# A change to a kernel

A Trainium2 kernel in Tile. Each change is traced through the code before it is run; then its result is given, and at the end why.

## The inputs

From the reference program:

~~~python
D_MODEL = 2048
BATCH = 1
SEQ = 256
DEPTH = 1
HEAD_DIM = 128
N_HEADS_TOTAL = D_MODEL // HEAD_DIM
N_HEADS_MOBA = N_HEADS_TOTAL // 2
N_HEADS_SB = N_HEADS_TOTAL - N_HEADS_MOBA
W_MOBA = N_HEADS_MOBA * HEAD_DIM
W_SB = N_HEADS_SB * HEAD_DIM
D_MIX = W_MOBA + W_SB
D_FF = -(-8 * D_MODEL // (3 * 256)) * 256
MOBA_BLOCK = 256
MOBA_TOPK = 3
MOBA_Q_CHUNK = 32
SB_Q_BLOCK = 128
ROPE_THETA = 500000.0
ROT_DIM = HEAD_DIM // 4
RMS_EPS = 1e-6
FFN_RES_SCALE = 0.5
kernel_name = "hybrid_moba_stickbreaking_macaron_block"
_drawn_inputs = setup_inputs
def setup_inputs(seed: int = 0) -> dict:
    key = jax.random.key(seed)
    ks = jax.random.split(key, 20)
    def w(k, shape, fan_in):
        return jax.random.normal(k, shape, jnp.float32) * (fan_in ** -0.5)
    def gain(k, n):
        return 1.0 + 0.02 * jax.random.normal(k, (DEPTH, n), jnp.float32)
    return {
        "x": jax.random.normal(ks[0], (BATCH, SEQ, D_MODEL), jnp.float32),
        "ffn1_pre_g": gain(ks[1], D_MODEL),
        "ffn1_w_gate": w(ks[2], (DEPTH, D_MODEL, D_FF), D_MODEL),
        "ffn1_w_up": w(ks[3], (DEPTH, D_MODEL, D_FF), D_MODEL),
        "ffn1_w_down": w(ks[4], (DEPTH, D_FF, D_MODEL), D_FF),
        "ffn1_post_g": gain(ks[5], D_MODEL),
        "mix_pre_g": gain(ks[6], D_MODEL),
        "w_in": w(ks[7], (DEPTH, D_MODEL, 3 * D_MIX), D_MODEL),
        "moba_out_g": gain(ks[8], W_MOBA),
        "sb_out_g": gain(ks[9], W_SB),
        "w_out": w(ks[10], (DEPTH, D_MIX, D_MODEL), D_MIX),
        "mix_post_g": gain(ks[11], D_MODEL),
        "ffn2_pre_g": gain(ks[12], D_MODEL),
        "ffn2_w_gate": w(ks[13], (DEPTH, D_MODEL, D_FF), D_MODEL),
        "ffn2_w_up": w(ks[14], (DEPTH, D_MODEL, D_FF), D_MODEL),
        "ffn2_w_down": w(ks[15], (DEPTH, D_FF, D_MODEL), D_FF),
        "ffn2_post_g": gain(ks[16], D_MODEL),
    }
def setup_inputs(seed=0):
    import zlib
    import numpy as np
    out = dict(_drawn_inputs(seed))
    spreads = {}
    factors = {'ffn1_pre_g': 3.313,
     'ffn1_post_g': 4.795,
     'mix_pre_g': 2.767,
     'moba_out_g': 24.58,
     'sb_out_g': 23.548,
     'mix_post_g': 11.931,
     'ffn2_pre_g': 20.59,
     'ffn2_post_g': 36.637}
    for name, (base, spread) in spreads.items():
        noise = np.random.default_rng([zlib.crc32(name.encode()), seed]).standard_normal(out[name].shape)
        drawn = base * np.exp(spread * noise) if base else spread * noise
        out[name] = __import__('jax').numpy.asarray(drawn.astype(out[name].dtype))
    for name, factor in factors.items():
        out[name] = (out[name] * factor).astype(out[name].dtype)
    return out
~~~

## The kernel

This version passes the check below. Parts that the changes do not touch are left out, as marked.

~~~python
from collections import deque
from contextlib import ExitStack
import numpy as np
import concourse.bass as bass
import concourse.tile as tile
from concourse import mybir
from concourse._compat import with_exitstack
F32 = mybir.dt.float32
F32R = mybir.dt.float32r
I32 = mybir.dt.int32
AF = mybir.ActivationFunctionType
ALU = mybir.AluOpType
AX = mybir.AxisListType
P = 128
T = 256
NT = T // P
D = 2048
KD = D // P
FF = 5632
KF = FF // P
HD = 128
NH = 8
CH = 512
NC = D // CH
ROT = 32
THETA = 500000.0
EPS = 1e-6
NEG = -1.0e30
RSQRT0 = float(0x5F3759DF)
SCALE = HD ** -0.5
G_MIXPRE, G_F2PRE, G_MOBA, G_SB, G_END = 0, 16, 32, 40, 48
M_TRI, M_NEGD, M_NEGS, M_COS, M_SIN, M_END = 0, 128, 512, 896, 1152, 1408
def constants():
# ... lines 34 to 43 left out
    ang = (np.arange(T, dtype=np.float32)[:, None] * freq.astype(np.float32)[None, :]).T
    cos, sin = np.cos(ang), np.sin(ang)
    m[:ROT, M_COS:M_COS + T] = np.concatenate([cos, cos])
    m[:ROT, M_SIN:M_SIN + T] = np.concatenate([-sin, sin])
    return c, m
class Weights:
    RAW, PARTS, WIDTH = 3, 3, 1024
    def __init__(self, nc, pool):
        self.nc, self.pool = nc, pool
        self.blocks, self.raw, self.pieces, self.parts = [], {}, [], {}
        self.loaded = self.split = 0
    def add(self, w, k0, nk, c0, cols):
        b = len(self.blocks)
        src = w[k0 * P:(k0 + nk) * P, c0:c0 + cols].rearrange("(k p) f -> p k f", p=P)
        self.blocks.append((src, nk, cols))
        step = self.WIDTH // cols
        ids = []
        for k in range(0, nk, step):
            ids.append(len(self.pieces))
            self.pieces.append((b, k, min(step, nk - k), cols))
        return ids
    def load_to(self, i):
        while self.loaded <= min(i, len(self.blocks) - 1):
            src, nk, cols = self.blocks[self.loaded]
            t = self.pool.tile([P, nk, cols], F32, tag="raw", name=f"raw{self.loaded}", bufs=self.RAW)
# ... lines 69 to 86 stand in the diff
        return self.parts.pop(i)
@with_exitstack
def hybrid_layer(ctx: ExitStack, tc: tile.TileContext, a):
    nc = tc.nc
    const = ctx.enter_context(tc.tile_pool(name="const", bufs=1))
    big = ctx.enter_context(tc.tile_pool(name="big", bufs=1))
    wpool = ctx.enter_context(tc.tile_pool(name="wpool", bufs=2))
    tmp = ctx.enter_context(tc.tile_pool(name="tmp", bufs=2))
    psum = ctx.enter_context(tc.tile_pool(name="psum", bufs=8, space=bass.MemoryType.PSUM))
    def bank(name):
        return psum.tile([P, 512], F32, tag="ps", name=name)
    W = Weights(nc, wpool)
    todo = deque()
    def step(n=1):
        for _ in range(min(n, len(todo))):
            todo.popleft()()
    plan = {}
    def plan_ffn(n):
        wg, wu, wd = (a[f"ffn{n}_w_{x}"] for x in ("gate", "up", "down"))
        for fp in range(KF // 2):
            c0 = fp * 2 * P
            if fp == 0:
                plan["gu", n, fp] = []
                for c in range(4):
                    for j, w in ((0, wg), (1, wu)):
                        plan["gu", n, fp] += [(j, 4 * c, i) for i in W.add(w, 4 * c, 4, c0, 2 * P)]
            else:
                plan["gu", n, fp] = [
                    (j, 8 * b + 4 * s, i) for j, w in ((0, wg), (1, wu)) for b in range(2)
                    for s, i in enumerate(W.add(w, 8 * b, 8, c0, 2 * P))
                ]
        for half in range(2):
            plan["down", n, half] = [i for b in range(KF // 2) for i in W.add(wd, 2 * b, 2, half * 1024, 1024)]
    def plan_mix():
        for g in (1, 0):
            b0 = g * 3 * NH
            for half in range(2):
                plan["v", g, half] = [
                    (4 * b + 2 * s, i) for b in range(4)
                    for s, i in enumerate(W.add(a["w_in"], 4 * b, 4, (b0 + 2 * NH) * P + half * 512, 512))
                ]
            for hp in range(NH // 2):
                for j in range(2):
                    c0 = (b0 + j * NH + 2 * hp) * P
# ... lines 131 to 139 stand in the diff
    nc.scalar.preload_act_table(AF.Silu)
    ident = const.tile([P, P], F32, name="ident")
    graw1 = tmp.tile([KD, P], F32, tag="acc", name="graw1")
    graw = tmp.tile([G_END, P], F32, tag="acc", name="graw")
    xn = const.tile([P, NT, D], F32, name="xn")
    xv = a["x"].rearrange("(t p) d -> p t d", p=P)
    def load_x(c, t):
        nc.sync.dma_start(xn[:, t, c * CH:(c + 1) * CH], xv[:, t, c * CH:(c + 1) * CH])
    load_x(0, 0)
    nc.scalar.dma_start(ident, a["ident"])
    nc.scalar.dma_start(graw1, a["ffn1_pre_g"].rearrange("o (k p) -> (o k) p", p=P))
    W.load_to(0)
    load_x(0, 1)
    W.load_to(1)
    load_x(1, 0)
    load_x(1, 1)
    W.load_to(2)
    for c in (2, 3):
        for t in range(NT):
            load_x(c, t)
    for off, name in ((G_MIXPRE, "mix_pre_g"), (G_F2PRE, "ffn2_pre_g"), (G_MOBA, "moba_out_g"), (G_SB, "sb_out_g")):
        g = a[name].rearrange("o (k p) -> (o k) p", p=P)
        nc.gpsimd.dma_start(graw[off:off + g.shape[0], :], g)
    G1 = const.tile([P, KD], F32, name="G1")
    G = const.tile([P, G_END], F32, name="G")
    ones = const.tile([P, P], F32, name="ones")
    nc.vector.memset(ones, 1.0)
    def turn_gains(dst, src, n):
        gp = bank("gp")
        nc.tensor.transpose(gp[:, :n], src, ident[:n, :n])
        nc.vector.tensor_copy(dst, gp[:, :n])
    def row_gain(name, factor=1.0):
        g = a[name]
        t = const.tile([P, D], F32, tag="rows", name=f"r_{name}")
        nc.gpsimd.dma_start(t, bass.AP(tensor=g.tensor, offset=g.offset, ap=[[0, P], [1, D]]))
        if factor != 1.0:
            nc.gpsimd.tensor_scalar_mul(t, t, factor)
        return t
    order = ExitStack()
    def ordered():
        order.enter_context(tc.manual_schedule(engines={nc.tensor.engine, nc.vector.engine, nc.scalar.engine, nc.gpsimd.engine}))
    def run_all(steps):
        for f in steps:
            f()
    def weave(xs, ys):
        for m in range(max(len(xs), len(ys))):
            run_all(xs[m:m + 1])
            run_all(ys[m:m + 1])
    def rsqrt(v, s):
        h, u, y = (s[:, j:j + 1] for j in range(3))
        more = [
            lambda: nc.vector.tensor_scalar(u, y, y, h, op0=ALU.mult, op1=ALU.mult),
            lambda: nc.vector.scalar_tensor_tensor(y, u, 1.5, y, op0=ALU.add, op1=ALU.mult),
        ]
        return y, [
            lambda: nc.vector.tensor_scalar(y.bitcast(I32), v.bitcast(I32), -0.5, RSQRT0, op0=ALU.mult, op1=ALU.add),
            lambda: nc.vector.tensor_scalar_mul(h, v, -0.5),
        ] + more * 3
    class RowSq:
        def __init__(self, name):
            self.name = name
            self.ss = tmp.tile([P, NT, NC], F32, tag="ssq", name=f"ssq_{name}")
        def add(self, t, c, src):
            d = tmp.tile([P, CH], F32, tag="sq", name="sqd", bufs=1)
            nc.scalar.activation(d, src, AF.Square, accum_out=self.ss[:, t, c:c + 1])
        def rstd(self, t):
            s = tmp.tile([P, 6], F32, tag="st", name=f"rs_{self.name}{t}", bufs=6)
            tot, base, v = (s[:, j:j + 1] for j in (3, 4, 5))
            y, steps = rsqrt(v, s)
            return y, [
                lambda: nc.vector.reduce_sum(tot, self.ss[:, t, :NC - 1], axis=AX.X),
                lambda: nc.vector.tensor_scalar(base, tot, 1.0 / D, EPS, op0=ALU.mult, op1=ALU.add),
            ], [
                lambda: nc.vector.tensor_scalar(v, self.ss[:, t, NC - 1:], 1.0 / D, base, op0=ALU.mult, op1=ALU.add),
            ] + steps
    class FeatSq:
        def __init__(self, name):
            self.name, self.n = name, 0
            self.acc = tmp.tile([P, T], F32, tag="acc", name=f"acc_{name}")
        def add(self, src):
            if self.n == 0:
                nc.scalar.activation(self.acc, src, AF.Square)
            else:
                sq = tmp.tile([P, T], F32, tag="right", name="sqf")
                nc.scalar.activation(sq, src, AF.Square)
                nc.gpsimd.tensor_add(self.acc, self.acc, sq)
            self.n += 1
        def rstd(self, n):
            ps = bank(f"ss_{self.name}")
            z = []
            for t in range(NT):
                nc.tensor.matmul(ps[:, t:t + 1], self.acc[:, t * P:(t + 1) * P], ones[:, 0:1], start=True, stop=True)
            steps = []
            for t in range(NT):
                s = tmp.tile([P, 6], F32, tag="st", name=f"rs_{self.name}{t}", bufs=6)
                nc.vector.tensor_scalar(s[:, 4:5], ps[:, t:t + 1], 1.0 / n, EPS, op0=ALU.mult, op1=ALU.add)
                y, more = rsqrt(s[:, 4:5], s)
                z.append(y)
# ... lines 238 to 243 stand in the diff
            lambda: nc.vector.scalar_tensor_tensor(
                dst[:, 1, :], src, gain, dst[:, 0, :].bitcast(F32), op0=ALU.mult, op1=ALU.subtract),
        )
    class Pre:
        def __init__(self, tag, gains, name, post=None):
            self.tag = tag
            self.xg = big.tile([P, KD, 2, T], F32R, tag=tag, name=f"xg_{name}")
            self.gains, self.name, self.post = gains, name, post
            self.sq = RowSq(f"pre_{name}")
            self.ready = set()
        def update(self, c, t, eng=None):
# ... lines 255 to 265 stand in the diff
                self.update(c, t)
            his, los = [], []
            for b in range(2):
                ks = range(4 * c + 2 * b, 4 * c + 2 * b + 2)
                ps = bank(f"xt_{self.name}{c}{b}")
                for j, k in enumerate(ks):
                    for h, t in enumerate(ts):
                        nc.tensor.transpose(ps[:, (w * j + h) * P:(w * j + h + 1) * P], xn[:, t, k * P:(k + 1) * P], ident)
                for j, k in enumerate(ks):
                    dst = self.xg[:, k, :, slice(ts[0] * P, (ts[-1] + 1) * P)]
                    hi, lo = split_rows(dst, ps[:, w * j * P:w * (j + 1) * P], self.gains[:, k:k + 1])
                    his.append(hi)
                    los.append(lo)
            return his, los
        def group(self, c, ts=(0, 1)):
            for steps in self.turn(c, ts):
                run_all(steps)
        def squares(self, c):
            for t in range(NT):
                self.sq.add(t, c, xn[:, t, c * CH:(c + 1) * CH])
        def columns(self):
            self.z = []
            for t in range(NT):
                z, before, after = self.sq.rstd(t)
# ... lines 290 to 300 stand in the diff
            k = k0 + j
            x = xs(k)
            for f, p in enumerate(ps):
                wh, wl = (w[:, j, f * P:(f + 1) * P] for w in (hi, lo))
                if only is None:
                    nc.tensor.matmul(p, wh, x, start=k == 0, stop=False)
                else:
                    sl = slice(only * P, (only + 1) * P)
                    p2 = p.rearrange("p (s t) -> p s t", s=2)
# ... lines 310 to 330 stand in the diff
                k, part = parts[m]
                mm_tok(ps[t], part, 0, x_of(k), t, k == 0, k == n - 1)
            end(ps, mm, ids[n - 1])
        else:
# ... lines 335 to 368 stand in the diff
        nc.scalar.copy(t, ps[:, T:])
        s = tmp.tile([P, T], F32, tag=tag, name=tag)
        nc.vector.tensor_add(s, ps[:, :T], t)
        return s
    class Post:
        def __init__(self, name, fg):
            self.fg, self.sq = fg, RowSq(f"post_{name}")
# ... lines 376 to 395 stand in the diff
            big.tile([P, m, 2, T], F32R, tag=tag, name=f"h{tag}{n}") for m, tag in zip((16, 16, 8, 4), tags)
        ]
        h_of = lambda ft: hparts[ft // 16][:, ft % 16] if ft < 40 else hparts[3][:, ft - 40]
        xs = lambda k: pre.xg[:, k]
        def gate(ps, g):
            def run():
                s = join(ps, "g")
                nc.vector.tensor_mul(s, s, pre.R)
                nc.scalar.activation(s, s, AF.Silu)
                g.append(s)
            return run
        def up(ps, g, ft):
            def run():
                u = join(ps, "u")
                nc.vector.tensor_mul(u, u, pre.R)
                nc.vector.tensor_mul(u, u, g[0])
                d = h_of(ft)
                nc.scalar.copy(d[:, 0, :], u)
# ... lines 414 to 445 stand in the diff
            pre.columns()
            todo.append(pre.spread)
        for fp in range(KF // 2):
            ps = [[bank(f"p0{n}_{fp}_{f}") for f in range(2)], None]
            ids = plan["gu", n, fp]
            if (n, fp) == (1, 2):
                turn_gains(G, graw, G_END)
            if fp == 0:
                ps[1] = [bank(f"p1{n}_{fp}_{f}") for f in range(2)]
                first_pair(ps, ids)
            else:
                for j, k0, i in ids:
                    ps[j] = ps[j] or [bank(f"p1{n}_{fp}_{f}") for f in range(2)]
                    mm_feat(ps[j], k0, W.get(i), xs)
                    step()
                    if fp == 1:
                        step()
            for f in range(2):
                g = []
                todo.append(gate(ps[0][f], g))
# ... lines 466 to 480 stand in the diff
    mix = {}
# ... lines 482 to 490 stand in the diff
    tri = mixc[:, M_TRI:M_TRI + P]
    negd = mixc[:, M_NEGD:M_NEGD + 3 * P]
    negs = mixc[:, M_NEGS:M_NEGS + 3 * P]
    cosv = mixc[:ROT, M_COS:M_COS + T]
    sinv = mixc[:ROT, M_SIN:M_SIN + T]
    xs = lambda k: pre.xg[:, k]
    qk = big.tile([P, 2, 2, NH, T], F32, tag="B", name="qk")
    vt = big.tile([P, 2, NT, NH * HD], F32, tag="C", name="vt")
    at = big.tile([P, 5, 3 * P], F32, tag="E", name="at")
    om = None
# ... lines 501 to 533 stand in the diff
                pre.squares(c)
            nc.scalar.preload_act_table_set("natural_log_exp_and_others")
            order.close()
            nc.gpsimd.dma_start(mixc, a["mconsts"])
            pre.columns()
            todo.append(pre.spread)
        for t in range(NT):
            nc.scalar.activation(vt[:, g, t, half * 512:(half + 1) * 512], pv[t], AF.Copy, scale=pre.z[t])
    def put_qk(ps, g, j, h):
        def run():
            s = join(ps, "g")
            q = qk[:, g, j, h, :]
            nc.vector.tensor_mul(q, s, pre.R)
            if g == 0:
                sh = tmp.tile([ROT, T], F32, tag="right", name="sh")
                nc.vector.stream_shuffle(sh, q[:ROT], swap)
                nc.gpsimd.tensor_mul(sh, sh, sinv)
                nc.gpsimd.tensor_mul(q[:ROT], q[:ROT], cosv)
                nc.gpsimd.tensor_add(q[:ROT], q[:ROT], sh)
        return run
    def out_head(g, h, p, ss):
        def run():
            po = bank(f"po{g}{h}")
# ... lines 557 to 563 stand in the diff
        q, k = qk[:, 0, 0, h, :], qk[:, 0, 1, h, :]
        e, p = at[:, h % 2], at[:, 2 + h % 2]
        halves = ((0, slice(0, P)), (1, slice(P, 3 * P)))
        def scores():
            sp = bank(f"sp{h}")
            nc.tensor.matmul(sp[:, :P], q[:, :P], k[:, :P], start=True, stop=True)
            nc.tensor.matmul(sp[:, P:3 * P], q[:, P:], k, start=True, stop=True)
            nc.vector.tensor_add(e, sp[:, :3 * P], negd)
            st = tmp.tile([P, 4, 2], F32, tag="sst", name="sst")
            for t, sl in halves:
                nc.vector.reduce_max(st[:, 0, t:t + 1], e[:, sl], axis=AX.X)
            nc.vector.tensor_scalar_mul(st[:, 1, :], st[:, 0, :], -SCALE)
            for t, sl in halves:
                nc.scalar.activation(e[:, sl], e[:, sl], AF.Exp, bias=st[:, 1, t:t + 1], scale=SCALE, accum_out=st[:, 2, t:t + 1])
            nc.vector.reciprocal(st[:, 3, :], st[:, 2, :])
            for t, sl in halves:
                nc.vector.tensor_scalar_mul(e[:, sl], e[:, sl], st[:, 3, t:t + 1])
        def turn():
            pt = bank(f"pt{h}")
            for j in range(3):
                nc.tensor.transpose(pt[:, j * P:(j + 1) * P], e[:, j * P:(j + 1) * P], ident)
            nc.scalar.copy(p, pt[:, :3 * P])
        return scores, turn, out_head(0, h, p, ss)
    def stick(h, ss):
        q, k = qk[:, 1, 0, h, :], qk[:, 1, 1, h, :]
        z, sp, e = at[:, h % 2], at[:, 2 + h % 2], at[:, 4]
        def logs():
            zp = bank(f"zp{h}")
            nc.tensor.matmul(zp[:, :T], k[:, :P], q, start=True, stop=True)
            nc.tensor.matmul(zp[:, T:3 * P], k[:, P:], q[:, P:], start=True, stop=True)
            nc.vector.scalar_tensor_tensor(z, zp[:, :3 * P], SCALE, negs, op0=ALU.mult, op1=ALU.add)
            nc.scalar.activation(e, z, AF.Abs)
            nc.scalar.activation(e, e, AF.Exp, scale=-1.0)
            nc.scalar.activation(e, e, AF.Ln, bias=1.0)
            nc.vector.scalar_tensor_tensor(sp, z, 0.0, e, op0=ALU.max, op1=ALU.add)
        def weigh():
            ps = bank(f"st{h}")
            nc.tensor.matmul(ps[:, :3 * P], tri, sp, start=True, stop=False)
            nc.tensor.matmul(ps[:, P:T], ones, sp[:, T:], start=False, stop=True)
            nc.vector.tensor_sub(z, z, ps[:, :3 * P])
# ... lines 604 to 616 stand in the diff
                    mm_feat(ps, k0, W.get(i), xs)
                    step(2)
                for f in range(1, -1, -1):
                    todo.appendleft(put_qk(ps[f], g, j, 2 * hp + f))
# ... lines 621 to 652 stand in the diff
        nc.sync.dma_start(ov[:, t, c * CH:(c + 1) * CH], xn[:, t, c * CH:(c + 1) * CH])
    def end_f2(post, take):
        def end(ps, mm, last):
            ordered()
            for m in range(3):
# ... lines 658 to 664 stand in the diff
            for c, eng in ((0, None), (2, nc.gpsimd), (1, None), (3, nc.gpsimd)):
# ... lines 666 to 672 stand in the diff
        return end
    ffn(2, mix["pre2"], "DACE", "ffn2_post_g", end_f2)
_INS = [
    "x", "ffn1_pre_g", "ffn1_w_gate", "ffn1_w_up", "ffn1_w_down", "ffn1_post_g", "mix_pre_g", "w_in", "moba_out_g",
    "sb_out_g", "w_out", "mix_post_g", "ffn2_pre_g", "ffn2_w_gate", "ffn2_w_up", "ffn2_w_down", "ffn2_post_g",
]
def kernel(**inputs):
    import concourse.bacc as _bacc
    from concourse.bass_utils import run_bass_kernel_spmd as _run
    nc = _bacc.Bacc("TRN2", target_bir_lowering=False, num_devices=1)
    arrays, args = {}, {}
    for name in _INS:
        v = np.ascontiguousarray(inputs[name])
        if v.ndim == 3:
            v = v[0]
        arrays[f"in_{name}_dram"] = v
        args[name] = nc.dram_tensor(f"in_{name}_dram", v.shape, mybir.dt.from_np(v.dtype), kind="ExternalInput").ap()
    for name, c in zip(("ident", "mconsts"), constants()):
        arrays[f"{name}_dram"] = c
        args[name] = nc.dram_tensor(f"{name}_dram", c.shape, F32, kind="ExternalInput").ap()
    args["out"] = nc.dram_tensor("out_dram", (T, D), F32, kind="ExternalOutput").ap()
# ... lines 694 to 696 left out
    return r.results[0]["out_dram"].reshape(1, T, D)
~~~

## The check

Each version is built for the chip and then run in the instruction-level simulator with its race detector on. The run must end, and the outputs must be finite and agree with the reference within bounds. A version can fail by a data race, a semaphore race, a deadlock, NaN or inf, wrong values, a read of memory that it has not written, or a refusal by the build. The simulator fills memory that was never written with NaN and refuses most reads of bytes that still belong to an earlier tile. Tile gives a tile its slot at its first write; tiles of one tag take their slots in the order in which the code first writes them, while other ready work may be reordered; a deadlock over slots is found when the kernel is built.

## Change 1, to the kernel above

~~~diff
--- before.py
+++ after.py
@@ -69,18 +69,22 @@
             self.nc.sync.dma_start(t, src)
             self.raw[self.loaded] = t
             self.loaded += 1
-    def split_to(self, i, low=None):
+    def split_next(self):
+        n = self.split
+        b, k, nk, cols = self.pieces[n]
+        self.load_to(b)
+        raw = self.raw[b][:, k:k + nk, :]
+        hi = self.pool.tile([P, nk, cols], F32R, tag="whi", name=f"whi{n}", bufs=self.PARTS)
+        lo = self.pool.tile([P, nk, cols], F32R, tag="wlo", name=f"wlo{n}", bufs=self.PARTS)
+        self.nc.scalar.copy(hi, raw)
+        self.parts[n] = (hi, lo, nk)
+        self.split += 1
+        def low(eng, k0=0, k1=nk):
+            eng.tensor_sub(lo[:, k0:k1], raw[:, k0:k1], hi[:, k0:k1].bitcast(F32))
+        return low, lambda eng: low(eng, 0, nk // 2), lambda eng: low(eng, nk // 2, nk)
+    def split_to(self, i, eng=None):
         while self.split <= min(i, len(self.pieces) - 1):
-            n = self.split
-            b, k, nk, cols = self.pieces[n]
-            self.load_to(b)
-            raw = self.raw[b][:, k:k + nk, :]
-            hi = self.pool.tile([P, nk, cols], F32R, tag="whi", name=f"whi{n}", bufs=self.PARTS)
-            lo = self.pool.tile([P, nk, cols], F32R, tag="wlo", name=f"wlo{n}", bufs=self.PARTS)
-            self.nc.scalar.copy(hi, raw)
-            (low or self.nc.vector).tensor_sub(lo, raw, hi.bitcast(F32))
-            self.parts[n] = (hi, lo, nk)
-            self.split += 1
+            self.split_next()[0](eng or self.nc.vector)
     def get(self, i, ahead=PARTS - 1):
         self.split_to(i + ahead)
         self.load_to(self.pieces[i][0] + self.RAW - 1)
@@ -131,9 +135,10 @@
                     plan["qk", g, hp, j] = [
                         (8 * b + 4 * s, i) for b in range(2) for s, i in enumerate(W.add(a["w_in"], 8 * b, 8, c0, 2 * P))
                     ]
-        for g in (1, 0):
-            for half in range(2):
-                plan["o", g, half] = [i for b in range(NH // 2) for i in W.add(a["w_out"], g * NH + 2 * b, 2, half * 1024, 1024)]
+        for half in range(2):
+            plan["o", half] = [
+                i for g in (1, 0) for b in range(NH // 2) for i in W.add(a["w_out"], g * NH + 2 * b, 2, half * 1024, 1024)
+            ]
     plan_ffn(1)
     plan_mix()
     plan_ffn(2)
@@ -238,6 +243,13 @@
                 steps.append(more)
             weave(*steps)
             return z
+    def along(z, name):
+        pr = bank(f"pr_{name}")
+        for t in range(NT):
+            nc.tensor.matmul(pr[:, t * P:(t + 1) * P], z[t].to_broadcast([P, P]), ident, start=True, stop=True)
+        R = tmp.tile([P, T], F32, tag="R", name=f"R_{name}")
+        nc.vector.tensor_copy(R, pr[:, :T])
+        return R
     def split_rows(dst, src, gain):
         return (
             lambda: nc.scalar.activation(dst[:, 0, :], src, AF.Copy, scale=gain),
@@ -255,11 +267,6 @@
             if self.post and (c, t) not in self.ready:
                 self.post.update(c, t, eng)
                 self.ready.add((c, t))
-        def settle(self):
-            self.post.finish()
-            for c in (2, 3):
-                for t in range(NT):
-                    self.update(c, t, None if c == 2 else nc.gpsimd)
         def turn(self, c, ts=(0, 1)):
             w = len(ts)
             for t in ts:
@@ -290,11 +297,7 @@
                 self.z.append(z)
                 run_all(before + after)
         def spread(self):
-            pr = bank(f"pr_{self.name}")
-            for t in range(NT):
-                nc.tensor.matmul(pr[:, t * P:(t + 1) * P], self.z[t].to_broadcast([P, P]), ident, start=True, stop=True)
-            self.R = tmp.tile([P, T], F32, tag="R", name=f"R_{self.name}")
-            nc.vector.tensor_copy(self.R, pr[:, :T])
+            self.R = along(self.z, self.name)
     def mm_feat(ps, k0, part, xs, only=None):
         hi, lo, nk = part
         for j in range(nk):
@@ -310,21 +313,22 @@
                     nc.tensor.matmul(p2[:, :, sl], wh, x[:, :, sl], start=k == 0 and only == 0, stop=False)
                 if only != 0:
                     nc.tensor.matmul(p[:, :T], wl, x[:, 0, :], start=False, stop=k == KD - 1)
-    def mm_tok(ps, part, j, x, t, first, last):
+    def mm_tok(ps, part, j, x, t, first, last, terms=(0, 1, 2)):
         hi, lo, _ = part
         xh, xl = (x[:, s, t * P:(t + 1) * P] for s in range(2))
         for cs in [[c] for c in range(len(ps))] if last else [range(len(ps))]:
-            for n, (y, w) in enumerate(((xh, hi), (xh, lo), (xl, hi))):
+            for n in terms:
+                y, w = ((xh, hi), (xh, lo), (xl, hi))[n]
                 for c in cs:
                     nc.tensor.matmul(ps[c], y, w[:, j, c * CH:(c + 1) * CH], start=first and n == 0, stop=last and n == 2)
-    def product(name, ids, x_of, done, end=None):
+    def product(name, ids, x_of, done, end=None, busy=1):
         ps = [[bank(f"{name}_{t}{c}") for c in range(2)] for t in range(NT)]
         n = len(ids)
         for k in range(n - 3 if end else n):
             part = W.get(ids[k])
             for t in range(NT):
                 mm_tok(ps[t], part, 0, x_of(k), t, k == 0, k == n - 1)
-            step()
+            step(busy)
         if end:
             parts = [(n - 3 + m, W.get(ids[n - 3 + m], 2 - m)) for m in range(3)]
             def mm(t, m):
@@ -335,34 +339,70 @@
             for t in range(NT):
                 for c in range(2):
                     done(t, c, ps[t][c])
-    def handover(post, take, before, pre_of):
+    def take_over(pre, mm, ids, need):
+        parts = [W.get(ids[m], 2 - m) for m in range(3)]
+        mm(0, parts[0], 0)
+        his, los10 = pre.turn(1, (0,))
+        run_all(his)
+        steps, others = pre.pending
+        weave(steps, others + los10[:need])
+        pre.update(0, 1)
+        pre.update(1, 1, nc.gpsimd)
+        mm(1, parts[1], 0)
+        mm(2, parts[2], 0)
+        pre.post.finish(2)
+        his, los = pre.turn(0, (1,))
+        run_all(his)
+        run_all(los)
+        run_all(los10[need:])
+        mm(0, parts[0], 1)
+        _, low0, low1 = W.split_next()
+        pre.post.finish()
+        low0(nc.vector)
+        low1(nc.gpsimd)
+        his, los = pre.turn(1, (1,))
+        run_all(his)
+        run_all(los)
+        mm(1, parts[1], 1)
+        W.split_next()[0](nc.gpsimd)
+        pre.update(2, 0)
+        pre.update(2, 1)
+        mm(2, parts[2], 1)
+        W.split_to(ids[0] + 5)
+        pre.update(3, 0, nc.gpsimd)
+        pre.update(3, 1, nc.gpsimd)
+    def handover(post, take, make):
         def end(ps, mm, last):
             ordered()
             for m in range(3):
                 mm(0, m)
             take(0, 0, ps[0][0])
             take(0, 1, ps[0][1])
-            run_all(post.column(0))
-            before()
-            pre = pre_of()
+            for steps in post.column(0):
+                run_all(steps)
+            pre = make()
             mm(1, 0)
             pre.update(0, 0)
-            W.split_to(last + 1, nc.gpsimd)
+            post.hold(2, 0, ps[0][0])
+            W.split_next()[0](nc.gpsimd)
+            post.hold(3, 0, ps[0][1])
             pre.update(1, 0)
             mm(1, 1)
-            W.split_to(last + 2, nc.gpsimd)
+            _, low10, low11 = W.split_next()
+            low11(nc.gpsimd)
             mm(1, 2)
-            post.finish(1)
             take(1, 0, ps[1][0])
             his, los = pre.turn(0, (0,))
             run_all(his[:2])
+            before, after = post.column(1)
+            run_all(before)
             run_all(los[:2])
+            low10(nc.vector)
             take(1, 1, ps[1][1])
             run_all(his[2:])
-            weave(post.column(1), los[2:])
-            W.split_to(last + 3, nc.gpsimd)
-            pre.update(0, 1)
-            pre.update(1, 1)
+            _, low0, low1 = W.split_next()
+            low1(nc.gpsimd)
+            pre.pending = after, [lambda: None] * 2 + los[2:] + [lambda: low0(nc.vector)]
         return end
     def join(ps, tag):
         t = tmp.tile([P, T], F32, tag="right", name="right")
@@ -376,20 +416,33 @@
             self.z, self.late = {}, []
         def column(self, t):
             self.z[t], before, after = self.sq.rstd(t)
-            return before + after
+            return before, after
         def update(self, c, t, eng=None):
             sl = slice(c * CH, (c + 1) * CH)
             x, f = xn[:, t, sl], self.fg[:, t, sl]
             if eng is None:
                 nc.vector.scalar_tensor_tensor(x, f, self.z[t], x, op0=ALU.mult, op1=ALU.add)
             else:
-                eng.tensor_scalar_mul(f, f, self.z[t])
+                nc.scalar.activation(f, f, AF.Copy, scale=self.z[t])
                 nc.gpsimd.tensor_add(x, x, f)
         def scale(self, c, t, src, rows):
             sl = slice(c * CH, (c + 1) * CH)
             nc.vector.tensor_mul(self.fg[:, t, sl], src, rows[:, sl])
+        def take(self, half, rows):
+            self.rows = rows
+            def done(t, c, ps):
+                self.sq.add(t, 2 * half + c, ps)
+                self.late.append(((2 * half + c, t), lambda: self.scale(2 * half + c, t, ps, rows)))
+                if half == 0:
+                    self.finish()
+            return done
+        def hold(self, c, t, src):
+            sl = slice(c * CH, (c + 1) * CH)
+            f = self.fg[:, t, sl]
+            nc.scalar.copy(f, src)
+            self.late = [x for x in self.late if x[0] != (c, t)] + [((c, t), lambda: nc.vector.tensor_mul(f, f, self.rows[:, sl]))]
         def finish(self, n=4):
-            run_all(self.late[:n])
+            run_all([f for _, f in self.late[:n]])
             self.late = self.late[n:]
     def ffn(n, pre, tags, row_name, end_of):
         hparts = [
@@ -414,32 +467,28 @@
                 nc.vector.tensor_sub(d[:, 1, :], u, d[:, 0, :].bitcast(F32))
             return run
         def first_pair(ps, ids):
-            hold = 3 if pre.post else 1
-            parts = []
-            for m in range(hold):
+            if pre.post:
+                first = 3
+                take_over(pre, lambda m, part, t: mm_feat(ps[ids[m][0]], ids[m][1], part, xs, t), [i for _, _, i in ids], 4)
+            else:
+                first = 1
+                j, k0, i = ids[0]
+                part = W.get(i)
+                mm_feat(ps[j], k0, part, xs, 0)
+                pre.group(0, (1,))
+                mm_feat(ps[j], k0, part, xs, 1)
+                W.split_to(i + 3)
+            sq = list(range(NC))
+            for m in range(first, len(ids)):
                 j, k0, i = ids[m]
-                parts.append(W.get(i, 2 - m))
-                mm_feat(ps[j], k0, parts[m], xs, 0)
-                if hold > 1 and m != 1:
-                    pre.group(1 - m // 2, (m // 2,))
-            if hold > 1:
-                pre.settle()
-            if hold == 1:
-                pre.group(0, (1,))
-            for m in range(hold):
-                j, k0, i = ids[m]
-                mm_feat(ps[j], k0, parts[m], xs, 1)
-                W.split_to(i + 3)
-                if hold > 1 and m == 0:
-                    pre.group(1, (1,))
-            sq = list(range(NC))
-            for m in range(hold, len(ids)):
-                j, k0, i = ids[m]
+                hi, lo, nk = W.get(i)
                 if m in (1, 3, 5):
+                    mm_feat(ps[j], k0, (hi, lo, nk // 2), xs)
                     pre.group((m + 1) // 2)
+                    mm_feat(ps[j], k0 + nk // 2, (hi[:, nk // 2:], lo[:, nk // 2:], nk - nk // 2), xs)
                 else:
                     pre.squares(sq.pop(0))
-                mm_feat(ps[j], k0, W.get(i), xs)
+                    mm_feat(ps[j], k0, (hi, lo, nk), xs)
             for c in sq:
                 pre.squares(c)
             order.close()
@@ -466,15 +515,8 @@
                 todo.append(up(ps[1][f], g, 2 * fp + f))
         rows = row_gain(row_name, 0.5)
         post = Post(f"f{n}", big.tile([P, NT, D], F32, tag=pre.tag, name=f"fg{n}"))
-        def take(half):
-            def done(t, c, ps):
-                post.sq.add(t, 2 * half + c, ps)
-                post.late.append(lambda: post.scale(2 * half + c, t, ps, rows))
-                if half == 0:
-                    post.finish()
-            return done
-        product(f"pd{n}0", plan["down", n, 0], h_of, take(0))
-        product(f"pd{n}1", plan["down", n, 1], h_of, None, end_of(post, take(1)))
+        product(f"pd{n}0", plan["down", n, 0], h_of, post.take(0, rows))
+        product(f"pd{n}1", plan["down", n, 1], h_of, None, end_of(post, post.take(1, rows)))
     pre1 = Pre("D", G1, "f1")
     turn_gains(G1, graw1, KD)
     pre1.group(0, (0,))
@@ -482,9 +524,10 @@
     def next_pre(key, *args):
         def make():
             mix[key] = Pre(*args)
+            return mix[key]
         return make
     def end_f1(post, take):
-        return handover(post, take, next_pre("pre", "A", G[:, G_MIXPRE:G_MIXPRE + KD], "mix", post), lambda: mix["pre"])
+        return handover(post, take, next_pre("pre", "A", G[:, G_MIXPRE:G_MIXPRE + KD], "mix", post))
     ffn(1, pre1, "ABCE", "ffn1_post_g", end_f1)
     pre = mix["pre"]
     mixc = const.tile([P, M_END], F32, tag="rows", name="mixc")
@@ -501,33 +544,25 @@
     swap = [(i + ROT // 2) % ROT for i in range(ROT)]
     def project_v(g, half):
         pv = {}
-        def mm(k0, part, ts=(0, 1)):
+        def mm(m, part, ts):
             for t in ts:
                 if t not in pv:
                     pv[t] = bank(f"pv{g}{half}{t}")
-            for j in range(part[2]):
-                k = k0 + j
-                for t in ts:
-                    mm_tok([pv[t]], part, j, pre.xg[:, k], t, k == 0, k == KD - 1)
+                for terms in ((0, 1), (2,)):
+                    for j in range(part[2]):
+                        k = ids[m][0] + j
+                        mm_tok([pv[t]], part, j, pre.xg[:, k], t, k == 0, k == KD - 1, terms)
         ids = plan["v", g, half]
         rest = 0
         if (g, half) == (1, 0):
             rest = 3
-            parts = [W.get(ids[m][1], 2 - m) for m in range(rest)]
-            for m in range(rest):
-                mm(ids[m][0], parts[m], (0,))
-                if m != 1:
-                    pre.group(1 - m // 2, (m // 2,))
-            pre.settle()
-            for m in range(rest):
-                mm(ids[m][0], parts[m], (1,))
-                W.split_to(ids[m][1] + 3)
-                if m == 0:
-                    pre.group(1, (1,))
+            take_over(pre, lambda m, part, t: mm(m, part, (t,)), [i for _, i in ids], 2)
         for m in range(rest, len(ids)):
+            part = W.get(ids[m][1])
+            mm(m, part, (0,))
             if rest and m in (3, 5):
                 pre.group((m + 1) // 2)
-            mm(ids[m][0], W.get(ids[m][1]))
+            mm(m, part, (1,))
             step()
         if rest:
             for c in range(NC):
@@ -557,7 +592,7 @@
             v = vt[:, g, :, h * HD:(h + 1) * HD]
             nc.tensor.matmul(po[:, :T], v[:, 0, :], p[:, :T], start=True, stop=False)
             nc.tensor.matmul(po[:, P:T], v[:, 1, :], p[:, T:], start=False, stop=True)
-            run_all(split_rows(om[:, g * NH + h], po[:, :T], G[:, G_MOBA + g * NH + h:G_MOBA + g * NH + h + 1]))
+            nc.scalar.copy(qk[:, g, 0, h, :], po[:, :T])
             ss.add(po[:, :T])
         return run
     def moba(h, ss):
@@ -604,13 +639,27 @@
             nc.scalar.activation(z, z, AF.Exp)
         return logs, weigh, out_head(1, h, z, ss)
     sums = [FeatSq("a"), FeatSq("b")]
+    def norm(g):
+        z, R = [], []
+        def scale(h):
+            def run():
+                k = g * NH + h
+                t = tmp.tile([P, T], F32, tag="u", name="on")
+                hi, lo = om[:, k, 0], om[:, k, 1]
+                c = G_MOBA + k
+                nc.vector.scalar_tensor_tensor(t, qk[:, g, 0, h, :], G[:, c:c + 1], R[0], op0=ALU.mult, op1=ALU.mult)
+                nc.scalar.copy(hi, t)
+                nc.vector.tensor_sub(lo, t, hi.bitcast(F32))
+            return run
+        return [
+            lambda: z.extend(sums[g].rstd(NH * HD)), lambda: None, lambda: R.append(along(z, f"o{g}")),
+        ] + [scale(h) for h in range(NH)]
     for g, head in ((1, stick), (0, moba)):
         for half in range(2):
             project_v(g, half)
         if om is None:
             om = big.tile([P, 2 * NH, 2, T], F32R, tag="D", name="om")
         for hp in range(NH // 2):
-            new = []
             for j in range(2):
                 ps = [bank(f"pq{g}{hp}{j}{f}") for f in range(2)]
                 for k0, i in plan["qk", g, hp, j]:
@@ -621,32 +670,17 @@
             s0, s1 = head(2 * hp, sums[g]), head(2 * hp + 1, sums[g])
             for x, y in zip(s0, s1):
                 todo.extend((x, y))
+        todo.extend(norm(g))
     post = Post("mix", big.tile([P, NT, D], F32, tag="A", name="fgm"))
-    def take_o(g, half):
-        def done(t, c, ps):
-            cc = 2 * half + c
-            f = post.fg[:, t, cc * CH:(cc + 1) * CH]
-            if g == 1:
-                nc.scalar.activation(f, ps, AF.Copy, scale=zg[t])
-            else:
-                nc.vector.scalar_tensor_tensor(f, ps, zg[t], f, op0=ALU.mult, op1=ALU.add)
-                post.sq.add(t, cc, f)
-                post.late.append(lambda: post.scale(cc, t, f, rows))
-                if half == 0:
-                    post.finish()
-        return done
-    for g in (1, 0):
-        if g == 0:
+    rows = row_gain("mix_post_g")
+    order_o = [g * NH + h for g in (1, 0) for h in range(NH)]
+    def x_o(k):
+        if k == NH:
             step(len(todo))
-            rows = row_gain("mix_post_g")
-        zg = sums[g].rstd(NH * HD)
-        x_of = lambda k: om[:, g * NH + k]
-        product(f"pw{g}0", plan["o", g, 0], x_of, take_o(g, 0))
-        end = None
-        if g == 0:
-            end = handover(
-                post, take_o(0, 1), next_pre("pre2", "B", G[:, G_F2PRE:G_F2PRE + KD], "f2", post), lambda: mix["pre2"])
-        product(f"pw{g}1", plan["o", g, 1], x_of, take_o(g, 1), end)
+        return om[:, order_o[k]]
+    product("pw0", plan["o", 0], x_o, post.take(0, rows), busy=3)
+    product("pw1", plan["o", 1], x_o, None, handover(
+        post, post.take(1, rows), next_pre("pre2", "B", G[:, G_F2PRE:G_F2PRE + KD], "f2", post)))
     ov = a["out"].rearrange("(t p) d -> p t d", p=P)
     def put(post, c, t, eng=None):
         post.update(c, t, eng)
@@ -658,7 +692,8 @@
                 mm(0, m)
             for c in range(2):
                 take(0, c, ps[0][c])
-            run_all(post.column(0))
+            for steps in post.column(0):
+                run_all(steps)
             post.finish()
             for m in range(3):
                 mm(1, m)
@@ -666,7 +701,9 @@
                 put(post, c, 0, eng)
             for c in range(2):
                 take(1, c, ps[1][c])
-            weave(post.column(1), [lambda: None] * 3 + post.late)
+            before, after = post.column(1)
+            run_all(before)
+            weave(after, [lambda: None] * 3 + [f for _, f in post.late])
             for c, eng in ((0, None), (1, nc.gpsimd), (2, None), (3, None)):
                 put(post, c, 1, eng)
             order.close()
~~~

### Trace

1. Hunks in order.
- `Weights`: `split_next` writes `whi` and returns closures that write `wlo` (tags of 3 slots each).
- `plan["o"]` is joined over both groups.
- `along` is factored out (one bank, tag `R`); `settle` is removed.
- `mm_tok` gains `terms`; `product` gains `busy`.
- `take_over` is new and `handover` leaves work in `pre.pending`.
- `Post.update` moves a multiply to ScalarE; `Post.take` and `Post.hold` are new.
- `first_pair` and `project_v` call `take_over`.
- `out_head` writes raw output into `qk`; `norm` fills `om` (tag `D`) later.
- The output projection becomes two products; `end_f2` takes column steps in two parts.

2. Weight slots in `handover`. The last three parts hold all three slots. The first `split_next()` comes after `mm(1, 0)`, the second after `mm(1, 1)`, the third after `mm(1, 2)`, so each slot's last reader is already written in the code. `wlo` for the second piece is first written by `low11`, for the third by `low1`: the same order as the pieces. In `take_over` the next splits follow `mm(0, parts[0], 1)`, `mm(1, parts[1], 1)` and `mm(2, parts[2], 1)`. No slot cycle appears.

3. Are all halves of the low weights written before use? Piece 1 is whole. Piece 2 gets `low11` and then `low10(nc.vector)`. Piece 3 gets `low1`, and `low0` sits in `pre.pending`, run by the weave before `mm(2, parts[2], 0)`. `W.get(ids[m], 2 - m)` asks for no split beyond the third piece. The weights are complete.

4. PSUM banks at the second handover. `hold(2, 0, ...)` and `hold(3, 0, ...)` replace the late reads of `ps[0]`, so two product banks remain with late readers. The second bank of `turn(0, (0,))` is pending: 3. `mm(0, ...)` takes two for the gate: 5. `turn(1, (0,))` takes two: 7. The weave runs the pending rows and all four of `los10`, freeing three: 4. `mm(1, ...)` takes two: 6. `turn(0, (1,))` takes two: exactly 8. `finish()` then frees the two product banks. It fits.

5. What does `pre.pending` hold back? `turn(c, ts)` appends one `hi` and one `lo` closure per k, so for `c = 0` the list `los` covers k = 0, 1, 2, 3. `handover` runs `his[:2]`, `los[:2]`, `his[2:]`. It stores `after, [lambda: None] * 2 + los[2:] + ...`. At its end, `xg[:, 2, 1, 0:128]` and `xg[:, 3, 1, 0:128]` have no writer issued.

6. Who reads those rows first, in the mix? `take_over` begins `mm(0, parts[0], 0)`, before `steps, others = pre.pending` is run. For `project_v`, `W.add(a["w_in"], 4 * b, 4, ..., 512)` has `step = 1024 // 512 = 2`, so part 0 is k = 0, 1. Both have their `lo`. `mm(1, ...)` uses k = 2, 3 after the weave, and `mm(2, ...)` uses k = 4, 5, covered by `los10[:2]`. The mix handover is closed by the part size of two.

7. The same question for `ffn(2, ...)`. At `fp == 0`, `W.add(w, 4 * c, 4, c0, 2 * P)` has 256 columns, `step = 1024 // 256 = 4`, hence one piece of `nk = 4`. `ids[0]` is `(0, 0, i)`. The call is `mm_feat(ps[0], 0, part, xs, 0)`, with j = 0..3 and therefore k = 0..3. With `only = 0` it issues `nc.tensor.matmul(p2[:, :, sl], wh, x[:, :, sl], ...)`. Here `x = pre.xg[:, k]` is `[P, 2, T]`, and the middle `:` takes both the high and low rows.

8. Could another line write the low rows of k = 2, 3 before that matmul? Between the end of `handover` and `first_pair` come the `hparts` tiles and the bank handles; none runs `los[2:]`. Inside `take_over` the only run is `weave(steps, others + los10[:need])`, after `mm(0, parts[0], 0)` and `turn(1, (0,))`. `need = 4` enlarges the later list and does not move the pending rows earlier. A dependency tracker sees a read followed by a later write, so it orders the subtraction after the matmul; the TensorE order is also fixed by `ordered()`. The matmuls for k = 2 and k = 3 thus read bytes this tile has never written.

9. What lies there? `pre2` is `Pre("pre2"-key, "B", ...)`, with `xg` taking tag `B`, which has one buffer and previously held `qk`. Those bytes still carry `qk` data, which the simulator refuses to read. The removed code, `weave(post.column(1), los[2:])`, had issued these writes inside the handover.

10. Remaining places, the attention output. `out_head` overwrites `qk[:, g, 0, h, :]` after that head's `scores` or `logs` read it. After group 1 the queue holds 8 + 11 = 19 steps. `project_v` for group 0 runs 16 and the first qk loop runs up to 8, so `om[:, 8 + h]` is written before `x_o`. For group 0, `product` with `busy=3` plus `step(len(todo))` at `k == NH` drains the rest before `om[:, 0]` is read. `R_o1` and `R_o0` share two slots with `R_mix`, and the last `put_qk` precedes `R_o0`.

11. `mm_tok` with `terms`: `start` is set only at k = 0, n = 0, and `stop` only at k = 15, n = 2, which is the last instruction for the bank. The Trainium skill's PSUM page says a start flag clears a bank's written bits; one start per group in its own bank keeps that safe. `m = 3` multiplies k = 6, 7 and m = 4 needs chunk 2, supplied by `group(2)` at m = 3.

12. `hold` and `finish(2)`: late order is (2,0), (3,0), (2,1), (3,1), so the first two are scaled before the updates of chunks 2 and 3, and the rest by `finish()`. The `split_next` copies are ScalarE SBUF operands; GpSimd receives only SBUF. These places close.

13. Weighing: no slot or bank cycle was found that would stop the build earlier. The one fault is certain on every schedule: in the second feed-forward's take-over, the first gate matmuls read the low rows of k = 2 and 3 before their writers. The forecast is a refused read of bytes still holding the earlier tile's data.

Verdict before the run: it reads memory that it has not written, or goes out of bounds (chance of passing: 4 in 100).

### Result

The version read memory that it had not written, or went out of bounds.

~~~text
RuntimeError: Attempt to read data for sbuf tensor xg_f2_9596 (id: 1359) accessed memory that's potentially conflicting with
  - qk_6230 (line 540, id: 894)
~~~

## Trying a fix

Steps 5 to 9 found this fault: xg_f2 in the message is pre2.xg, and the qk of line 540 held tag B before it. The first gate piece needs the pending low rows of k = 2 and 3; the mix's piece does not, so need can select them.

~~~diff
--- before.py
+++ after.py
@@ -342,9 +342,10 @@
     def take_over(pre, mm, ids, need):
         parts = [W.get(ids[m], 2 - m) for m in range(3)]
+        steps, others = pre.pending
+        run_all(others[2:need])
         mm(0, parts[0], 0)
         his, los10 = pre.turn(1, (0,))
         run_all(his)
-        steps, others = pre.pending
-        weave(steps, others + los10[:need])
+        weave(steps, others[:2] + others[need:] + los10[:need])
         pre.update(0, 1)
         pre.update(1, 1, nc.gpsimd)
~~~

With need = 4, others[2:4] are exactly the two low-row subtractions, now issued before the first gate matmul. The weave keeps the two empty steps, low0 and los10. With need = 2 the early slice is empty and the mix order stays as it was. The transposes' bank is freed sooner, so the bank peak does not rise. What remains is a second fault that the refused read hid, likely late in ffn2 or in the output path. Chance of passing: 86 in 100.

The patched version passed the check.

The pass confirms the cure in the simulator; the patched version was not run on a chip. The two low-row writes now precede their first reader, an order that the data needs. The patch gives up, for the second feed-forward only, weaving these two subtractions with the column-1 steps; the mix keeps its order. The second fault that the forecast allowed for did not show. The printed code shows no other place to mend.

## Why change 1 failed

The rule is the checker's: most reads of bytes that still belong to an earlier tile are refused, this matmul's among them, and here the later tile's own write stood after the read in the code. Before the change, `handover` issued every `los` closure itself, so no caller depended on the size of its first part.

A chip would be harmed too (not run): the code itself puts the write after the read, so the matmul would take old `qk` values without an error.

The trace in hindsight. The forecast was right. Steps 5 to 9 decided it, and they hold against the code and the message. Step 6 rightly separates the mix handover, where 1024 // 512 = 2 keeps part 0 to k = 0 and 1. The first run reached the simulator, so the build had found no deadlock over slots or banks. What comes after the failing read was untested by that run; the patched version keeps those lines and passes, which bears out the trace's finding of no other fault there.

To carry over. When a change parks operand writes in a pending list, compare the k values that the next consumer's first part covers with the k values already written, separately for each caller, since here two callers shared the handover with parts of two and four.
